# A change to a kernel

A Trainium2 kernel in Tile for eight cores. Each change is traced through the code before it is run; then its result is given, and at the end why.

## The inputs

From the reference program:

~~~python
D_MODEL = 2048
BATCH = 1
SEQ = 256
DEPTH = 2
CHUNK = 64
N_META = 16
D_FF = 4 * D_MODEL
MIX_WIDTH = D_MODEL
POOL_WIDTH = MIX_WIDTH // 2
POOL_WINDOWS = (2, 4, 8, 16)
POOL_GROUP = POOL_WIDTH // len(POOL_WINDOWS)
SSM_WIDTH = MIX_WIDTH - POOL_WIDTH
SSM_GROUP_CH = 16
SSM_GROUPS = SSM_WIDTH // SSM_GROUP_CH
SSM_STATE = 64
DT_MIN = 0.001
DT_MAX = 0.1
HEAD_DIM = 128
N_HEADS = D_MODEL // HEAD_DIM
N_KV_HEADS = 4
KV_GROUP = N_HEADS // N_KV_HEADS
IDX_HEADS = 16
IDX_DIM = 64
ROPE_THETA = 500000.0
ROPE_FRAC = 4
TOPK_MAX = 256
Q_BLOCK = 128
EPS = 1e-6
N_EVEN = (DEPTH + 1) // 2
N_ODD = DEPTH // 2
Q_W = N_HEADS * HEAD_DIM
KV_W = N_KV_HEADS * HEAD_DIM
IQ_W = IDX_HEADS * IDX_DIM
C_IN_WIDTH = Q_W + 2 * KV_W + IQ_W + IDX_DIM + IDX_HEADS
kernel_name = 'hybrid_pool_s5_dsa_block'
_drawn_inputs = setup_float32
def setup_float32(seed: int = 0) -> dict:
    key = jax.random.key(0)
    ks = jax.random.split(key, 24)
    f32 = jnp.float32
    def nrm(k, shape, s):
        return jax.random.normal(k, shape, f32) * s
    n_idx = jnp.arange(SSM_STATE, dtype=f32)
    return {
        'x': nrm(ks[0], (BATCH, SEQ, D_MODEL), 1.0),
        'meta': nrm(ks[1], (N_META, D_MODEL), 1.0),
        'norm_g': 1.0 + nrm(ks[2], (DEPTH, 4, D_MODEL), 0.02),
        'ab_w_in': nrm(ks[3], (N_EVEN, D_MODEL, MIX_WIDTH), D_MODEL ** -0.5),
        'pool_w': nrm(ks[4], (N_EVEN, len(POOL_WINDOWS), POOL_GROUP, POOL_GROUP), POOL_GROUP ** -0.5),
        'pool_scale': 1.0 + nrm(ks[5], (N_EVEN, POOL_WIDTH), 0.02),
        's5_lambda_re': -0.5 + nrm(ks[6], (N_EVEN, SSM_GROUPS, SSM_STATE), 0.01),
        's5_lambda_im': math.pi * n_idx + nrm(ks[7], (N_EVEN, SSM_GROUPS, SSM_STATE), 0.01),
        's5_log_dt': jax.random.uniform(ks[8], (N_EVEN, SSM_GROUPS), f32, math.log(DT_MIN), math.log(DT_MAX)),
        's5_b_re': nrm(ks[9], (N_EVEN, SSM_GROUPS, SSM_STATE, SSM_GROUP_CH), (2.0 * SSM_GROUP_CH) ** -0.5),
        's5_b_im': nrm(ks[10], (N_EVEN, SSM_GROUPS, SSM_STATE, SSM_GROUP_CH), (2.0 * SSM_GROUP_CH) ** -0.5),
        's5_c_re': nrm(ks[11], (N_EVEN, SSM_GROUPS, SSM_GROUP_CH, SSM_STATE), (2.0 * SSM_STATE) ** -0.5),
        's5_c_im': nrm(ks[12], (N_EVEN, SSM_GROUPS, SSM_GROUP_CH, SSM_STATE), (2.0 * SSM_STATE) ** -0.5),
        's5_d': nrm(ks[13], (N_EVEN, SSM_GROUPS, SSM_GROUP_CH), 1.0),
        's5_w_glu': nrm(ks[14], (N_EVEN, SSM_WIDTH, SSM_WIDTH), SSM_WIDTH ** -0.5),
        'ab_w_out': nrm(ks[15], (N_EVEN, MIX_WIDTH, D_MODEL), MIX_WIDTH ** -0.5),
        'c_w_in': nrm(ks[16], (N_ODD, D_MODEL, C_IN_WIDTH), D_MODEL ** -0.5),
        'c_w_out': nrm(ks[17], (N_ODD, Q_W, D_MODEL), Q_W ** -0.5),
        'mlp_w1': nrm(ks[18], (DEPTH, D_MODEL, D_FF), D_MODEL ** -0.5),
        'mlp_w2': nrm(ks[19], (DEPTH, D_FF, D_MODEL), D_FF ** -0.5),
    }
def setup_float32(seed=0):
    import zlib
    import numpy as np
    out = dict(_drawn_inputs(seed))
    spreads = {}
    factors = {}
    for name, (base, spread) in spreads.items():
        noise = np.random.default_rng([zlib.crc32(name.encode()), seed]).standard_normal(out[name].shape)
        drawn = base * np.exp(spread * noise) if base else spread * noise
        out[name] = __import__('jax').numpy.asarray(drawn.astype(out[name].dtype))
    for name, factor in factors.items():
        out[name] = (out[name] * factor).astype(out[name].dtype)
    return out
def setup_inputs():
    return {k: jnp.asarray(v).astype(jnp.bfloat16) for k, v in setup_float32(0).items()}
~~~

## The kernel

This version passes the check below. Parts that the changes do not touch are left out, as marked.

~~~python
import math
import numpy as np
import ml_dtypes
from concourse import mybir
import concourse.bass as bass
AF = mybir.ActivationFunctionType
OP = mybir.AluOpType
AX = mybir.AxisListType
bf = mybir.dt.bfloat16
hf = mybir.dt.float16
f32 = mybir.dt.float32
ALL = ("core_a", "core_b", "hbm")
G8 = [list(range(8))]
NB = ml_dtypes.bfloat16
T, TX, NM, KT = 272, 256, 16, 16
EPS = 1e-6
NC = 68
L = 4
def input_shard_spec():
    return {
        "x": (None, ALL, None),
        "meta": (ALL, None),
# ... lines 23 to 37 left out
def exch_pos():
    pos = []
    for h in range(2):
        for r in range(8):
            pos.append(2 * r + h)
            pos += [16 + 32 * r + 16 * h + j for j in range(16)]
    return np.array(pos)
def constants():
    pos = exch_pos()
    ident = np.eye(128, dtype=np.float32)
    p128 = np.zeros((128, 128), np.float32)
    for m in range(16):
# ... lines 50 to 57 left out
    for d in (128, 64):
# ... lines 59 to 66 left out
        tabs += [np.tile(c, (128 // d, 1)), np.tile(s, (128 // d, 1))]
    cb = np.concatenate([ident, p128, p64], axis=1).astype(NB)
    ct = np.concatenate(tabs, axis=1).astype(np.float16)
    idx = np.concatenate([np.arange(L + 1), L * np.arange(NC)]).astype(np.float32)
    cf = np.tile(idx[None, :], (128, 1)).astype(np.float32)
# ... lines 72 to 90 left out
    for h in range(2):
        for p in range(128):
            sl[p, h, 16 * h + p % 16] = 1
    return cb, ct, cf, pg.reshape(512, 3 * T).astype(np.float16), al.reshape(256, T), sl.reshape(128, 64)
def kernel(tc, ins, outs):
    from contextlib import ExitStack
    with ExitStack() as st:
        _kernel(tc, ins, outs, st)
def _kernel(tc, ins, outs, st):
    nc = tc.nc
    V, S, P, PE, SP = nc.vector, nc.scalar, nc.gpsimd, nc.tensor, nc.sync
# ... lines 102 to 107 left out
    def ps(dt=f32):
        cnt[0] += 1
        return pp.tile([128, 512 if dt == f32 else 1024], dt, name=f"ps{cnt[0]}", tag="ps")
    early = tc.sbuf_pool(name="early", bufs=1)
    cur = [early.__enter__()]
    def sb(shape, dt, name, tag=None):
        return cur[0].tile(shape, dt, name=name, tag=tag or name)
    def keep(shape, dt, name):
        return pool.tile(shape, dt, name=name)
    def mm(out, l, r, start, stop, **k):
        PE.matmul(out, l, r, start=start, stop=stop, **k)
    fz = pool.tile([128, 512], hf, name="fz")
    fbank = fp.tile([128, 512], f32, name="fbank")
    def fill(n):
        for _ in range(n):
            PE.matmul(fbank[:], fz[:, 0:128], fz[:], start=True, stop=True)
    tog = [0]
    def evac(out, in_):
        tog[0] += 1
        if tog[0] % 2:
            V.tensor_copy(out, in_)
        else:
            S.copy(out, in_)
    cb_n, ct_n, cf_n, pg_n, al_n, sl_n = constants()
    cb_d = nc.inline_tensor(cb_n, name="k_cb")
    ct_d = nc.inline_tensor(ct_n, name="k_ct")
    cf_d = nc.inline_tensor(cf_n, name="k_cf")
    pg_d = nc.inline_tensor(pg_n, name="k_pg")
    al_d = nc.inline_tensor(al_n, name="k_al")
    sl_d = nc.inline_tensor(sl_n, name="k_sl")
    pid = SP.partition_id()
    cb = keep([128, cb_n.shape[1]], bf, "cb")
    ctb = keep([128, 4 * T], hf, "ctb")
    w1t = keep([128, KT, 1024], bf, "w1t")
    w2t = keep([128, 8, 2048], bf, "w2t")
    xown = w2t[0:34, 3, :]
    ws = w2t[:, 4, :].rearrange("p (k c) -> p k c", k=KT)
    wp = w2t[:, 5:7, :].rearrange("p a b -> p (a b)").rearrange("p (k c) -> p k c", k=KT)
    wg = w2t[:, 7, 0:1024].rearrange("p (k c) -> p k c", k=8)
    pw = w2t[:, 7, 1024:1280].rearrange("p (k c) -> p k c", k=2)
    cf = sb([128, L + 1 + NC], f32, "cf")
    ngraw = keep([128, 128], bf, "ngraw")
    lamraw = sb([8, 128], bf, "lamraw")
    ldt = sb([128, 4], bf, "ldt")
    braw = sb([128, 2, 4, 16], bf, "braw")
    craw = sb([128, 2, 2, 64], bf, "craw")
    S.dma_start(out=xown[0:32, :], in_=ins["x"][0])
    S.dma_start(out=xown[32:34, :], in_=ins["meta"][:, :])
    S.dma_start(out=cb[:, 0:128], in_=cb_d[:, 0:128])
    S.dma_start(out=cf[:], in_=cf_d[:, :])
    ldv = ins["s5_log_dt"].rearrange("o (j e) -> o e j", e=2)
    for e in range(2):
        P.dma_start(out=ldt[64 * e : 64 * e + 64, :], in_=ldv[:, e, :].to_broadcast([64, 4]))
    for ri, b in enumerate(("s5_b_re", "s5_b_im")):
        P.dma_start(out=braw[:, ri, :, :], in_=ins[b][0].rearrange("(j e) n c -> (e n) j c", e=2))
    SP.dma_start(out=lamraw[0:4, :], in_=ins["s5_lambda_re"].rearrange("o (j e) n -> (o j) (e n)", e=2))
    SP.dma_start(out=lamraw[4:8, :], in_=ins["s5_lambda_im"].rearrange("o (j e) n -> (o j) (e n)", e=2))
    SP.dma_start(out=ngraw[:], in_=ins["norm_g"].rearrange("l i (k p) -> (l i k) p", p=128))
    wiv = ins["ab_w_in"][0].rearrange("(k p) c -> p k c", p=128)
    for ks in (slice(0, 8), slice(8, 16)):
        SP.dma_start(out=ws[:, ks, :], in_=wiv[:, ks, bass.ds(pid * 128 + 1024, 128)])
        if ks.start == 0:
            for ri, c in enumerate(("s5_c_re", "s5_c_im")):
                SP.dma_start(out=craw[:, ri, 0, :], in_=ins[c][0].rearrange("g c n -> (g c) n"))
    dcol = sb([128, 1], bf, "dcol")
    SP.dma_start(out=dcol[:], in_=ins["s5_d"].rearrange("o g c -> (g c) o"))
    pscol = sb([128, 1], bf, "pscol")
    SP.dma_start(out=pscol[:], in_=ins["pool_scale"].rearrange("o c -> c o"))
    pgt = sb([128, 3, T], hf, "pgt")
    wo = keep([128, 2, 2048], bf, "wo")
    gate_t = keep([1, 128], hf, "gate_t")
    ngate = [0]
    def gate(ap):
        i = ngate[0]
        ngate[0] += 1
        w = 2 if ap.dtype == f32 else 1
        o = gate_t[0:1, 2 * i : 2 * i + w]
        SP.dma_start(out=o.bitcast(ap.dtype) if ap.dtype != hf else o, in_=ap)
    loads = []
    def pump(ap, n=1):
        if loads:
            gate(ap)
        for _ in range(n):
            if loads:
                loads.pop(0)()
    def add(out, in_):
        loads.append(lambda: SP.dma_start(out=out, in_=in_))
    def load_w1(l):
        v = ins["mlp_w1"][l].rearrange("(k p) c -> p k c", p=128)
        for q in range(8):
            add(w1t[:, 2 * q : 2 * q + 2, :], v[:, 2 * q : 2 * q + 2, :])
    def load_w2(l):
        v = ins["mlp_w2"][l].rearrange("(k p) c -> p k c", p=128)
        for q in range(8):
            add(w2t[:, q, :], v[:, q, :])
    ident = cb[:, 0:128]
    p128 = cb[:, 128:256]
    p64 = cb[:, 256:384]
# ... lines 206 to 209 left out
    rsb2 = keep([128, 2, 8, KT * 17], hf, "rsb2")
    rsb = [rsb2[:, h] for h in range(2)]
    agb2 = keep([128, 8, 2, KT * 17], hf, "agb2")
    agb = [agb2[:, :, h, :] for h in range(2)]
    rsc = [rsb2[:, h, :, 0 : KT * 16] for h in range(2)]
    rbuf2 = keep([128, 8, 2, 17], f32, "rbuf2")
    rbuf = [rbuf2[:, :, h, :] for h in range(2)]
    scb = keep([128, 2, T], f32, "scb")
    mbuf = keep([128, 2, T], bf, "mbuf")
    obuf = [agb2[:].bitcast(bf).rearrange("p a h b -> p (a h b)")[:, 2048 * h : 2048 * h + 2048] for h in range(2)]
    shared = [t[:] for t in [ybuf, rsb2, scb, mbuf, agb2, rbuf2]]
    cc = st.enter_context(tc.collective(replica_groups=G8, shared_outs=shared, sems=44))
    sem = iter(cc.sems)
    def a2a(out, in_, pat="R p S f -> S p R f", later=None):
        s = next(sem)
        inc = cc.remote_dma_broadcast_einops(out, in_, remote_sem=s, rearrange=pat)
        if later is None:
            cc.wait_inc(s, inc, acquire=[out])
        else:
            later.append((s, inc, out))
    def gather(out, in_, pat="R p f -> S p R f"):
        s = next(sem)
        inc = cc.remote_dma_broadcast_einops(out, in_, remote_sem=s, repeat=pat)
        cc.wait_inc(s, inc, acquire=[out])
# ... lines 234 to 241 left out
    V.memset(mean1[:], 1.0 / 2048)
    wexp = sb([128, 2, L, 4, 2, 16], hf, "wexp")
    V.memset(wexp[:], 0.0)
    kl = sb([128, L, 128], hf, "kl")
    V.memset(kl[:], 0.0)
    caexp = sb([128, 2, L + 1, 4, 2, 16], hf, "caexp")
    P.memset(caexp[:], 0.0)
    identh = keep([128, 128], hf, "identh")
    ident32 = keep([32, 32], f32, "ident32")
    V.tensor_copy(identh[:], ident)
    V.tensor_copy(ident32[:], ident[0:32, 0:32])
    ops_ = ps(bf)
    for k in range(KT):
        PE.transpose(ops_[:, k * 34 : k * 34 + 34], xown[:, k * 128 : k * 128 + 128], ident[0:34, 0:34])
    lps = ps(bf)
    PE.transpose(lps[:, 0:8], lamraw[:], ident[0:8, 0:8])
    gps = ps(bf)
    PE.transpose(gps[:, 0:128], ngraw[:], ident)
    fill(4)
    lam = sb([128, 2, 4], f32, "lam")
# ... lines 262 to 265 left out
    V.tensor_tensor(
        marg[:],
        dl[:, 0, :].unsqueeze(2).to_broadcast([128, 4, L + 1]),
        cf[:, 0 : L + 1].unsqueeze(1).to_broadcast([128, 4, L + 1]),
        op=OP.mult,
    )
# ... lines 272 to 275 left out
    MAGIC = 1.5 * 2**23
    def turns(eng, lo, n, tag):
        a_ = sb([128, 2, 4, n], f32, f"ang{tag}")
        eng.tensor_tensor(
            a_[:, 1],
            dlp[:].unsqueeze(2).to_broadcast([128, 4, n]),
            cf[:, lo : lo + n].unsqueeze(1).to_broadcast([128, 4, n]),
            op=OP.mult,
        )
        eng.tensor_scalar(a_[:, 0], a_[:, 1], 0.25, None, op0=OP.add)
        yield a_
        r_ = sb([128, 2, 4, n], f32, f"rnd{tag}")
        eng.tensor_scalar(r_[:], a_[:], MAGIC, MAGIC, op0=OP.add, op1=OP.subtract)
        eng.tensor_tensor(a_[:], a_[:], r_[:], op=OP.subtract)
        yield a_
# ... lines 291 to 305 left out
    for h in range(2):
        V.tensor_tensor(
            xs[:, h, :, 1:17], xx[:, h], g0[:, 0].unsqueeze(2).to_broadcast([128, KT, 16]), op=OP.mult
        )
        gather(agb[h], xs[:, h].rearrange("p k j -> p (k j)"))
    sqx = sb([128, 2, KT, 17], bf, "sqx")
    S.activation(sqx[:, :, :, 1:17], xx, AF.Square)
    S.activation(sqx[:, :, :, 0], xm, AF.Square)
    S.copy(craw[:, :, 1, :], craw[:, :, 0, :])
    angb = next(big)
    xms = ps()
    for k in range(KT):
        mm(xms[:, 0:34], mean1[:], sqx[:, :, k, :], k == 0, k == KT - 1)
    xr = sb([128, 2, 17], f32, "xr")
    S.activation(xr[:].rearrange("p h j -> p (h j)"), xms[:, 0:34], AF.Sqrt, bias=epsc[:])
    cps = ps(bf)
    for ri in range(2):
        PE.transpose(cps[:, ri * 128 : ri * 128 + 128], craw[:, ri].rearrange("p d n -> p (d n)"), ident)
    tcnt = [0]
    def tt(a, b, op, shape=(128, 4), eng=None, dt_=f32):
        tcnt[0] += 1
        o = sb(list(shape), dt_, f"tt{tcnt[0]}")
        (eng or V).tensor_tensor(o[:], a, b, op=op)
        return o
    sq2 = tt(lam[:], lam[:], OP.mult, (128, 2, 4))
    den = tt(sq2[:, 0], sq2[:, 1], OP.add)
    V.reciprocal(den[:], den[:])
    lamd = tt(lam[:], den[:].unsqueeze(1).to_broadcast([128, 2, 4]), OP.mult, (128, 2, 4))
    pw2 = sb([128, 2, 4, L + 1], f32, "pw2")
    V.tensor_tensor(pw2[:], mag[:].unsqueeze(1).to_broadcast([128, 2, 4, L + 1]), trig[:], op=OP.mult)
    pw_re, pw_im = pw2[:, 0], pw2[:, 1]
    z2 = sb([128, 2, 4], f32, "z2")
    V.tensor_scalar(z2[:, 0], pw2[:, 0, :, 1], 1.0, None, op0=OP.subtract)
    V.tensor_copy(z2[:, 1], pw2[:, 1, :, 1])
    fa = tt(z2[:], lamd[:, 0].unsqueeze(1).to_broadcast([128, 2, 4]), OP.mult, (128, 2, 4))
    fb = tt(z2[:], lamd[:, 1].unsqueeze(1).to_broadcast([128, 2, 4]), OP.mult, (128, 2, 4))
    fre = tt(fa[:, 0], fb[:, 1], OP.add)
    fim = tt(fa[:, 1], fb[:, 0], OP.subtract)
    V.reciprocal(xr[:], xr[:])
    gather(rbuf2[:].rearrange("p r h j -> p r (h j)"), xr[:].rearrange("p h j -> p (h j)"))
    B4 = (128, 2, 4, 16)
    bx = tt(braw[:], fre[:].unsqueeze(1).unsqueeze(3).to_broadcast(list(B4)), OP.mult, B4)
    by = tt(braw[:], fim[:].unsqueeze(1).unsqueeze(3).to_broadcast(list(B4)), OP.mult, B4)
    bre = tt(bx[:, 0], by[:, 1], OP.subtract, (128, 4, 16))
    bim = tt(bx[:, 1], by[:, 0], OP.add, (128, 4, 16))
    def powers(t, n):
        return t[:, :, 0:n].rearrange("p j k -> p k j").unsqueeze(3).to_broadcast([128, n, 4, 16])
    def over_k(t, n):
        return t.unsqueeze(1).to_broadcast([128, n, 4, 16])
    gate(xr[0:1, 0, 0:1])
    SP.dma_start(out=wp, in_=wiv[:, :, bass.ds((pid // 2) * 256, 256)])
    SP.dma_start(out=cb[:, 128:], in_=cb_d[:, 128:])
    SP.dma_start(out=ctb[:], in_=ct_d[:, :])
    SP.dma_start(out=pgt[:].rearrange("p a b -> p (a b)"), in_=pg_d[bass.ds((pid // 2) * 128, 128), :])
    SP.dma_start(out=pw, in_=ins["pool_w"][0, 0].rearrange("(k p) c -> p k c", p=128))
    SP.dma_start(out=wg, in_=ins["s5_w_glu"][0].rearrange("(k p) c -> p k c", p=128))
    for i in range(2):
        SP.dma_start(out=wo[:, i, :], in_=ins["ab_w_out"][0][bass.ds(pid * 128 + 1024 * i, 128), :])
    load_w1(0)
    load_w2(0)
    for _ in range(1):
        loads.pop(0)()
    dec = sb([128, 2, 4, NC], f32, "dec")
    for i in range(2):
        P.tensor_copy(dec[:, i], mag[:, :, L : L + 1].to_broadcast([128, 4, NC]))
    P.memset(dec[:, :, :, 0], 0.0)
    cn = sb([128, 2, 4, 16], f32, "cn")
    cpv = cps[:, 0:256].rearrange("p (i j e c) -> p i j e c", i=2, j=4, e=2)
    for e in range(2):
        r = slice(64 * e, 64 * e + 64)
        S.copy(cn[r, 0], cpv[r, 0, :, e, :])
        S.mul(cn[r, 1], cpv[r, 1, :, e, :], -1.0)
    trigb = sb([128, 2, 4, NC], f32, "trigb")
    S.activation(trigb[:], angb[:], AF.Sin, scale=6.283185)
    S.activation(warm[:, 0:1], epsc[0:1, :], AF.Gelu_apprx_tanh)
    hres = keep([128, 2, KT, 17], f32, "hres")
    S.copy(hres[:, :, :, 1:17], xx)
    S.copy(hres[:, :, :, 0], xm)
    C4 = (128, L + 1, 4, 16)
    q1 = tt(powers(pw_re, L + 1), over_k(cn[:, 0], L + 1), OP.mult, C4, P)
    q2 = tt(powers(pw_im, L + 1), over_k(cn[:, 1], L + 1), OP.mult, C4, P)
    q3 = tt(powers(pw_re, L + 1), over_k(cn[:, 1], L + 1), OP.mult, C4, P)
    q4 = tt(powers(pw_im, L + 1), over_k(cn[:, 0], L + 1), OP.mult, C4, P)
    for e in range(2):
        r = slice(64 * e, 64 * e + 64)
        P.tensor_tensor(caexp[r, 0, :, :, e, :], q1[r], q2[r], op=OP.add)
        P.tensor_tensor(caexp[r, 1, :, :, e, :], q3[r], q4[r], op=OP.subtract)
    W4 = (128, L, 4, 16)
    m1 = tt(powers(pw_re, L), over_k(bre[:], L), OP.mult, W4)
    m2 = tt(powers(pw_im, L), over_k(bim[:], L), OP.mult, W4)
    m3 = tt(powers(pw_re, L), over_k(bim[:], L), OP.mult, W4)
    m4 = tt(powers(pw_im, L), over_k(bre[:], L), OP.mult, W4)
    for e in range(2):
        r = slice(64 * e, 64 * e + 64)
        V.tensor_tensor(wexp[r, 0, :, :, e, :], m1[r], m2[r], op=OP.subtract)
        V.tensor_tensor(wexp[r, 1, :, :, e, :], m3[r], m4[r], op=OP.add)
    cs16 = sb([128, 2, 4, NC], hf, "cs16")
    S.copy(cs16[:], trigb[:])
    dcf = sb([128, 1], f32, "dcf")
    V.tensor_copy(dcf[:], dcol[:])
    pscf = sb([128, 1], f32, "pscf")
    V.tensor_copy(pscf[:], pscol[:])
    av = [agb[h].rearrange("p r (k j) -> p r k j", k=KT) for h in range(2)]
    fill(6)
    ups = ps()
    for h in range(2):
        for k in range(KT):
            mm(ups[:, 136 * h : 136 * h + 136], ws[:, k, :], av[h][:, :, k, :], k == 0, k == KT - 1)
    wl = sb([128, 2, L, 128], hf, "wl")
    wps = ps(hf)
    for ri in range(2):
        for k in range(L):
            o = (ri * L + k) * 128
            PE.transpose(wps[:, o : o + 128], wexp[:, ri, k].rearrange("p j e c -> p (j e c)"), identh[:])
    us = sb([128, NC, L], hf, "us")
    usf = us[:].rearrange("p c s -> p (c s)")
    def to_natural(dst, h):
        m_ = dst[:, 0:16].rearrange("p (r h) -> p h r", h=2)[:, h]
        x_ = dst[:, 16:T].rearrange("p (r h j) -> p h r j", r=8, h=2)[:, h]
        return m_, x_
    for h in range(2):
        m_, x_ = to_natural(usf, h)
        uv = ups[:, 136 * h : 136 * h + 136].rearrange("p (r j) -> p r j", r=8)
        V.tensor_tensor(m_, uv[:, :, 0], rbuf[h][:, :, 0], op=OP.mult)
        V.tensor_tensor(x_, uv[:, :, 1:17], rbuf[h][:, :, 1:17], op=OP.mult)
    V.tensor_copy(wl[:, 0].rearrange("p k m -> p (k m)"), wps[:, 0:512])
    S.copy(wl[:, 1].rearrange("p k m -> p (k m)"), wps[:, 512:1024])
    gsc = sb([128, 2, 4, NC], hf, "gsc")
    cosr, sinr = trigb[:, 0], trigb[:, 1]
    sps = []
    for j in range(4):
        s_ = ps()
        sps.append(s_)
        for ri in range(2):
            for s in range(L):
                mm(
                    s_[:, ri * NC : (ri + 1) * NC],
                    wl[32 * j : 32 * j + 32, ri, L - 1 - s, :],
                    us[32 * j : 32 * j + 32, :, s],
                    s == 0,
                    s == L - 1,
                    tile_position=(32 * j, 0),
                )
    kps = ps()
    for j in range(4):
        for ri in range(2):
            mm(
                kps[32 * j : 32 * j + 32, 0 : L * 32],
                wexp[:, ri, 0, j].rearrange("p e c -> p (e c)"),
                caexp[:, ri, 0:L, j].rearrange("p k e c -> p k (e c)"),
                ri == 0,
                ri == 1,
                tile_position=(0, 32 * j),
            )
    for j in range(4):
        r = slice(32 * j, 32 * j + 32)
        S.copy(kl[r, :, 32 * j : 32 * j + 32], kps[r, 0 : L * 32].rearrange("p (k m) -> p k m", k=L))
    upT = sb([128, 2, 2, 136], hf, "upT")
    ups2 = []
    for c in range(2):
        tp = ps()
        ups2.append(tp)
        for h in range(2):
            for k in range(KT):
                mm(tp[:, 136 * h : 136 * h + 136], wp[:, k, c * 128 : c * 128 + 128], av[h][:, :, k, :], k == 0, k == KT - 1)
    wrot = sb([128, 2, 4, NC], f32, "wrot")
    for j in range(4):
        v = sps[j][:, 0 : 2 * NC].rearrange("p (i c) -> p i c", i=2)
        t1 = wk.tile([128, 2, NC], f32, name="t1")
        t2 = wk.tile([128, 2, NC], f32, name="t2")
        V.tensor_tensor(t1[:], v, cosr[:, j, :].unsqueeze(1).to_broadcast([128, 2, NC]), op=OP.mult)
        V.tensor_tensor(t2[:], v, sinr[:, j, :].unsqueeze(1).to_broadcast([128, 2, NC]), op=OP.mult)
        V.tensor_tensor(wrot[:, 0, j, :], t1[:, 0, :], t2[:, 1, :], op=OP.add)
        V.tensor_tensor(wrot[:, 1, j, :], t1[:, 1, :], t2[:, 0, :], op=OP.subtract)
    V.tensor_tensor_scan(
        gsc[:].rearrange("p i j c -> p (i j c)"),
        dec[:].rearrange("p i j c -> p (i j c)"),
        wrot[:].rearrange("p i j c -> p (i j c)"),
        0.0,
        op0=OP.mult,
        op1=OP.add,
    )
    V.scalar_tensor_tensor(kl[:, 0, :], ident, dcf[:, 0:1], kl[:, 0, :], op0=OP.mult, op1=OP.add)
    hst = sb([128, 2, 4, NC], hf, "hst")
    u1 = sb([128, 2, 4, NC], hf, "u1")
    u2 = sb([128, 2, 4, NC], hf, "u2")
    V.tensor_tensor(u1[:], gsc[:], cs16[:, 0].unsqueeze(1).to_broadcast([128, 2, 4, NC]), op=OP.mult)
    V.tensor_tensor(u2[:], gsc[:], cs16[:, 1].unsqueeze(1).to_broadcast([128, 2, 4, NC]), op=OP.mult)
    V.tensor_tensor(hst[:, 0], u1[:, 0], u2[:, 1], op=OP.subtract)
    V.tensor_tensor(hst[:, 1], u1[:, 1], u2[:, 0], op=OP.add)
    yps = ps()
    yv = yps[:, 0:T].rearrange("p (c s) -> p c s", s=L)
    for lag in range(L):
        mm(yv[:, :, lag:L], kl[:, lag, :], us[:, :, 0 : L - lag], lag == 0, False, skip_group_check=True)
    for s in range(L):
        for j in range(4):
            for ri in range(2):
                mm(
                    yv[32 * j : 32 * j + 32, 1:NC, s],
                    caexp[:, ri, s + 1, j].rearrange("p e c -> p (e c)"),
                    hst[:, ri, j, 0 : NC - 1],
                    False,
                    s == L - 1 and ri == 1,
                    tile_position=(0, 32 * j),
                    skip_group_check=True,
                )
    ysend = sb([128, 2, 8, 17], hf, "ysend")
    for h in range(2):
        m_, x_ = to_natural(yps, h)
        S.activation(ysend[:, h, :, 0], m_, AF.Gelu_apprx_tanh)
        S.activation(ysend[:, h, :, 1:17], x_, AF.Gelu_apprx_tanh)
    gather(ybuf[:], ysend[:].rearrange("p h r j -> p (h r j)"))
    pump(ysend[0:1, 0, 0, 0:1], 6)
    for c in range(2):
        tp = ups2[c]
        for h in range(2):
            V.tensor_tensor(
                upT[:, c, h, :].rearrange("p (r j) -> p r j", r=8),
                tp[:, 136 * h : 136 * h + 136].rearrange("p (r j) -> p r j", r=8),
                rbuf[h],
                op=OP.mult,
            )
    utok = sb([128, 3, 256], hf, "utok")
    tp = ps(hf)
    for c in range(2):
        uf = upT[:, c].rearrange("p h n -> p (h n)")
        for t, n in ((0, 128), (1, 128), (2, 16)):
            PE.transpose(tp[0:n, 256 * t + 128 * c : 256 * t + 128 * c + 128], uf[:, 128 * t : 128 * t + n], identh[:])
    S.copy(utok[:, 0:2, :].rearrange("p a b -> p (a b)"), tp[:, 0:512])
    S.copy(utok[0:16, 2, :], tp[0:16, 512:768])
    fill(3)
    diff = sb([128, 2, T], hf, "diff")
    for c in range(2):
        tp = ps()
        cs = slice(c * 128, c * 128 + 128)
        mm(tp[:, 0:T], utok[:, 0, cs], pgt[:, 0, :], True, False)
        mm(tp[:, 0:T], utok[:, 1, cs], pgt[:, 1, :], False, False)
        mm(tp[:, 0:T], utok[0:16, 2, cs], pgt[0:16, 2, :], False, True)
        evac(diff[:, c, :], tp[:, 0:T])
    fill(3)
    tp = ps()
    for c in range(2):
        mm(tp[:, 0:T], pw[:, c, :], diff[:, c, :], c == 0, c == 1)
    ypool = sb([128, T], hf, "ypool")
    V.tensor_scalar(ypool[:], tp[:, 0:T], pscf[:, 0:1], None, op0=OP.mult)
    yhalf = sb([128, T], hf, "yhalf")
    V.tensor_scalar(yhalf[:], ysend[:].rearrange("p h r j -> p (h r j)"), 0.5, None, op0=OP.mult)
    fill(5)
    zps = ps()
    for r in range(8):
        mm(zps[:, 0:T], wg[:, r, :], ybuf[:, r, :], r == 0, r == 7)
    th = sb([128, T], hf, "th")
    S.activation(th[:], zps[:, 0:T], AF.Tanh, scale=0.5)
    yg = sb([128, T], hf, "yg")
    V.scalar_tensor_tensor(yg[:], th[:], 1.0, yhalf[:], op0=OP.add, op1=OP.mult)
    S.activation(warm[:, 1:2], epsc[0:1, :], AF.Sqrt)
    def run(main, *sides):
        sides = list(sides)
        n = 0
        for _ in main:
            n += 1
            for it in sides:
                if n >= it[0]:
                    next(it[1], None)
        for it in sides:
            for _ in it[1]:
                pass
    def groups(n, g):
        return [(i, min(g, n - i)) for i in range(0, n, g)]
    def project(h, nt, kts, lhs, rhs, recv, tag, pumps=(), cuts=(KT,)):
        n = 8 * nt
        c0, later = 0, []
        send = wk.tile([128, 8, KT, nt], hf, name=f"send{tag}", tag="send")
        for m0, g in groups(KT, 512 // n):
            t_ = ps()
            for i in range(g):
                for k in range(kts):
                    mm(t_[:, i * n : (i + 1) * n], lhs(k, m0 + i), rhs(k), k == 0, k == kts - 1)
                if i < g - 1:
                    yield
# ... lines 586 to 589 left out
            if m0 in pumps:
                pump(send[0:1, 0, m0, 0:1], pumps[m0])
            if m0 + g in cuts:
                c1 = m0 + g
# ... lines 594 to 604 left out
    def gains(l, gi):
        return gT[:, l, gi, :].unsqueeze(2)
    def rsqrt(src, nt, tag):
        r_ = wk.tile([128, nt], f32, name=f"r{tag}", tag="r", bufs=4)
        S.activation(r_[:], src, AF.Sqrt, bias=epsc[:])
        V.reciprocal(r_[:], r_[:])
        return r_
    def residual(
        h, nt, recv, l, gi, res, hn, tag, nxt=None, out=None, rout=None, pads=2, lp=(0, 0), cuts=(KT,), gcuts=(KT,)
    ):
        S3 = [128, KT, nt]
        def parts(c):
            return [(a, b, [128, b - a, nt]) for a, b in zip((0,) + tuple(c), c)]
        if nxt:
            gg = wk.tile([128, KT], f32, name=f"gg{tag}", tag="gg")
            V.tensor_tensor(gg[:], gT[:, l, gi, :], gT[:, nxt[0], nxt[1], :], op=OP.mult)
            rg = wk.tile(S3, f32, name=f"rg{tag}", tag="rg")
            V.tensor_tensor(rg[:], res, gains(*nxt).to_broadcast(S3), op=OP.mult)
        yield
        sq = wk.tile(S3, bf, name=f"sq{tag}", tag="sq")
        mg = wk.tile(S3, f32, name=f"mg{tag}", tag="mg")
        if nxt:
            mgg = wk.tile(S3, f32, name=f"mgg{tag}", tag="mgg")
        for a, b, sh in parts(cuts):
            mp = ps()
            mv = mp[:, 0 : (b - a) * nt].rearrange("p (k j) -> p k j", j=nt)
            for r in range(8):
                mm(mp[:, 0 : (b - a) * nt], ident, recv[:, r, a * nt : b * nt], r == 0, r == 7)
            S.activation(sq[:, a:b], mv, AF.Square)
            if nxt:
                V.tensor_tensor(mgg[:, a:b], mv, gg[:, a:b].unsqueeze(2).to_broadcast(sh), op=OP.mult)
            if b < KT:
                V.tensor_tensor(mg[:, a:b], mv, gains(l, gi)[:, a:b].to_broadcast(sh), op=OP.mult)
                yield
        V.tensor_tensor(mg[:, a:b], mv, gains(l, gi)[:, a:b].to_broadcast(sh), op=OP.mult)
        yield
        t_ = ps()
        for k in range(KT):
            mm(t_[:, 0:nt], mean1[:], sq[:, k, :], k == 0, k == KT - 1)
        r_ = rsqrt(t_[:, 0:nt], nt, tag)
        if nxt:
            a_ = wk.tile(S3, hf, name=f"as{tag}", tag="as")
            for a, b, sh in parts(gcuts):
                V.tensor_tensor(mgg[:, a:b], mgg[:, a:b], r_[:].unsqueeze(1).to_broadcast(sh), op=OP.mult)
                V.tensor_tensor(a_[:, a:b], mgg[:, a:b], rg[:, a:b], op=OP.add)
                gather(out[:, :, a * nt : b * nt], a_[:, a:b].rearrange("p k j -> p (k j)"))
            if lp[0]:
                pump(a_[0:1, KT - 1, 0:1], lp[0])
            yield
            gcuts = (KT,)
        for a, b, sh in parts(gcuts):
            V.tensor_tensor(mg[:, a:b], mg[:, a:b], r_[:].unsqueeze(1).to_broadcast(sh), op=OP.mult)
            V.tensor_tensor(hn[:, a:b], mg[:, a:b], res[:, a:b], op=OP.add)
        if nxt:
            sq = wk.tile(S3, bf, name=f"sr{tag}", tag="sq")
            S.activation(sq[:], hn, AF.Square)
        yield
        for _ in range(pads):
            yield
        if nxt:
            t_ = ps()
            for k in range(KT):
                mm(t_[:, 0:nt], mean1[:], sq[:, k, :], k == 0, k == KT - 1)
            r_ = rsqrt(t_[:, 0:nt], nt, tag + "r")
            gather(rout, r_[:])
            last[0] = r_[0:1, 0:1]
            yield
    def mlp_up(h, nt, src, rb, f_, tag, pumps=(), cuts=(0, KT)):
        n = 8 * nt
        v = src.rearrange("p r (k j) -> p r k j", k=KT)
        for m0, g in groups(8, 512 // n):
            t_ = ps()
            for a, b in zip(cuts, cuts[1:]) if m0 == 0 else [(0, KT)]:
                for i in range(g):
                    for k in range(a, b):
                        m = m0 + i
                        mm(
                            t_[:, i * n : (i + 1) * n],
                            w1t[:, k, m * 128 : m * 128 + 128],
                            v[:, :, k, :],
                            k == 0 and (i == 0 or m0 > 0 or len(cuts) == 2),
                            k == KT - 1,
                            skip_group_check=True,
                        )
                    if i < g - 1 and b == KT:
                        yield
            rl = wk.tile([128, g * n], hf, name=f"rl{tag}{m0}", tag="rl", bufs=3)
            S.activation(rl[:], t_[:, 0 : g * n], AF.Relu)
            rv = rl[:].rearrange("p (m r j) -> p m r j", m=g, r=8)
            V.tensor_tensor(rv, rv, rb.unsqueeze(1).to_broadcast([128, g, 8, nt]), op=OP.mult)
            V.tensor_tensor(f_[:, m0 : m0 + g, :].rearrange("p m n -> p (m n)"), rl[:], rl[:], op=OP.mult)
            if m0 in pumps:
                pump(f_[0:1, m0, 0:1], pumps[m0])
            yield
    def mlp_down(h, nt, f_, recv, tag, pumps=(), cuts=(KT,)):
        return project(
            h, nt, 8, lambda k, m: w2t[:, k, m * 128 : m * 128 + 128], lambda k: f_[:, k, :], recv, tag, pumps, cuts
        )
    def each(*gens):
        for g in gens:
            yield from g
    def drain(*gens):
        run(each(*gens))
    def chains(a, b):
        next(a)
        fill(1)
        next(a)
        fill(2)
        next(a)
        fill(2)
        next(b), next(a)
        fill(2)
        next(b), next(b)
        fill(3)
    def after_r(n):
        pump(last[0], n)
        yield
    w0 = []
    for h in range(2):
        hs = slice(136 * h, 136 * h + 136)
        srcs = (ypool, yg)
        w0.append(
            project(
                h, 17, 2, lambda k, m: wo[:, k, m * 128 : m * 128 + 128], lambda k, hs=hs: srcs[k][:, hs], rsb[h],
                f"a{h}", ({}, {15: 1})[h], ((9, KT), (KT,))[h],
            )
        )
    hs0 = [keep([128, KT, 17], f32, f"h0{h}") for h in range(2)]
    hs1 = [keep([128, KT, 17], f32, f"h1{h}") for h in range(2)]
    rs = [
        residual(h, 17, rsb[h], 0, 1, hres[:, h], hs0[h][:], f"b{h}", (0, 2), agb[h], rbuf[h], 0, ((1, 0), (0, 0))[h],
            cuts=((9, KT), (KT,))[h], gcuts=((8, KT), (KT,))[h]) for h in range(2)
    ]
    next(rs[0]), next(rs[1])
    drain(*w0)
    early.__exit__(None, None, None)
    cur[0] = st.enter_context(tc.sbuf_pool(name="late", bufs=1, reuse_waits="tile"))
    cw = ins["c_w_in"][0].rearrange("(k p) c -> p k c", p=128)
    cqi = sb([128, KT, 128], bf, "cqi")
    cki = sb([128, KT, 2, 64], bf, "cki")
    cwi = sb([128, KT, 16], bf, "cwi")
    cq = sb([128, KT, 256], bf, "cq")
    ckv = sb([128, KT, 2, 128], bf, "ckv")
    alt = sb([32, T], f32, "alt")
    cwo = sb([128, 2, 2048], bf, "cwo")
    half_k = [slice(0, 8), slice(8, 16)]
    for ks in half_k:
        add(cqi[:, ks], cw[:, ks, bass.ds(pid * 128 + 3072, 128)])
    add(cki[:, :, 0, :], cw[:, :, 4096:4160])
    add(cwi[:], cw[:, :, 4160:4176])
    for i in range(2):
        for ks in half_k:
            add(ckv[:, ks, i, :], cw[:, ks, bass.ds((pid // 2) * 128 + 2048 + 512 * i, 128)])
    for ks in half_k:
        add(cq[:, ks], cw[:, ks, bass.ds(pid * 256, 256)])
    sel = sb([128, 2, 32], f32, "sel")
    add(sel[:].rearrange("p a b -> p (a b)"), sl_d[:, :])
    add(alt[:], al_d[bass.ds(pid * 32, 32), :])
    for k in range(2):
        add(cwo[:, k, :], ins["c_w_out"][0, k * 128 : k * 128 + 128, :])
    load_w1(1)
    load_w2(1)
    ff = [wk.tile([128, 8, 136], hf, name=f"f0{h}", tag="f") for h in range(2)]
    chains(*rs)
    run(
        each(*[mlp_up(h, 17, agb[h], rbuf[h], ff[h], f"e{h}", (), ((0, 8, KT), (0, KT))[h]) for h in range(2)]),
        (1, rs[0]),
        (3, each(rs[1], after_r(15))),
    )
    rs = [
        residual(h, 17, rsb[h], 0, 3, hs0[h][:], hs1[h][:], f"g{h}", (1, 0), agb[h], rbuf[h], 3) for h in range(2)
    ]
    next(rs[0]), next(rs[1])
    drain(mlp_down(0, 17, ff[0], rsb[0], "f0"))
    V.tensor_copy(cki[:, :, 1, :], cki[:, :, 0, :])
    run(mlp_down(1, 17, ff[1], rsb[1], "f1", {0: 2}), (6, rs[0]))
    def proj(h, w, meta, t_=None):
        t_ = t_ or ps()
        lo = 0 if meta else 1
        n = 8 * (17 - lo)
        for k in range(KT):
            mm(t_[:, 0:n], w(k), av[h][:, :, k, lo:17], k == 0, k == KT - 1)
        return t_[:, 0:n].rearrange("p (r j) -> p r j", r=8)
    def rope(dst, src, perm, ct, st_, n, tag, mid=None):
        t_ = ps()
        mm(t_[:, 0 : 8 * n], perm, src, True, True)
        a_ = wk.tile([128, 8, n], hf, name=f"ro{tag}", tag=f"ro{n}")
        b_ = wk.tile([128, 8, n], hf, name=f"rb{tag}", tag=f"rb{n}")
        V.tensor_tensor(a_[:], src, ct, op=OP.mult)
        if mid:
            mid()
        V.tensor_tensor(b_[:], t_[:, 0 : 8 * n].rearrange("p (r j) -> p r j", r=8), st_, op=OP.mult)
        V.tensor_tensor(dst, a_[:], b_[:], op=OP.add)
    kiT = sb([128, 2, 8, 17], hf, "kiT")
    qiT = sb([128, 2, 8, 16], hf, "qiT")
# ... lines 800 to 803 left out
    raw17 = lambda n_: wk.tile([128, 8, 17], hf, name=n_, tag="raw17", bufs=3)
    raw16 = lambda n_: wk.tile([128, 8, 16], hf, name=n_, tag="raw16", bufs=3)
    def indexer(h):
        t_ = proj(h, lambda k: cki[:, k].rearrange("p a b -> p (a b)"), True)
        xk = raw17(f"xki{h}")
        V.tensor_tensor(xk[:], t_, rbuf[h], op=OP.mult)
        yield
        t_ = proj(h, lambda k: cqi[:, k, :], False)
        xq = raw16(f"xqi{h}")
        S.copy(xq[:], t_)
        rope(kiT[:, h], xk[:], p64, c64[:, h], s64[:, h], 17, f"ki{h}")
        yield
        t_ = ps()
        for k in range(KT):
            mm(t_[0:16, 0:128], cwi[:, k, :], av[h][:, :, k, 1:17], k == 0, k == KT - 1)
        wt = wk.tile([16, 128], hf, name=f"wt{h}", tag="wt")
        S.copy(wt[:], t_[0:16, 0:128])
        if h == 1:
            relus(0)
# ... lines 823 to 827 left out
        t_ = ps(hf)
        PE.transpose(t_[:, 0:16], wt[:], identh[0:16, 0:16])
        S.copy(wi[:, h, :], t_[:, 0:16])
        yield
    def keys(h):
        t_ = proj(h, lambda k: ckv[:, k, 0, :], True)
        x_ = raw17(f"xk{h}")
        V.tensor_tensor(x_[:], t_, rbuf[h], op=OP.mult)
        yield
        t_ = proj(h, lambda k: ckv[:, k, 1, :], True)
        V.tensor_tensor(vT[:, h], t_, rbuf[h], op=OP.mult)
        rope(kT[:, h], x_[:], p128, c128[:, h], s128[:, h], 17, f"k{h}")
        yield
    sc = 128 ** -0.5
    def queries(h):
        xs_ = []
        for e in range(2):
            t_ = proj(h, lambda k: cq[:, k, e * 128 : e * 128 + 128], False)
            x_ = raw16(f"xq{h}{e}")
            V.scalar_tensor_tensor(x_[:], t_, sc, rbuf[h][:, :, 1:17], op0=OP.mult, op1=OP.mult)
            xs_.append(x_)
            yield
        for e in range(2):
            rope(qT[:, e, h], xs_[e][:], p128, c128[:, h, :, 1:17], s128[:, h, :, 1:17], 16, f"q{h}{e}")
        yield
# ... lines 853 to 857 left out
    def relus(h):
        for e in (1, 0):
            t_ = ps()
            r = slice(64 * e, 64 * e + 64)
            mm(t_[:, 0:T], qiT[r, h].rearrange("p r j -> p (r j)"), kif[r, :], True, True, tile_position=(64 * e, 0))
            x_ = wk.tile([128, T], f32, name=f"sr{h}{e}", tag=f"sr{e}")
            if e:
                S.activation(x_[:], t_[:, 0:T], AF.Relu)
                rl[h, 1] = x_
            else:
                rl[h, 0] = (x_, t_)
    def heads(h):
        V.tensor_copy(wsel[:, h, :], wi[:, h, bass.ds(pv * 2, 2)])
    def first_head(h):
        x_, t_ = rl[h, 0]
        V.tensor_scalar(x_[:], t_[:, 0:T], 0.0, wsel[:, h, 0:1], op0=OP.max, op1=OP.mult)
    def scores(h):
        x0, x1 = rl[h, 0][0][:], rl[h, 1][:]
        if h:
            V.scalar_tensor_tensor(scs[:, h, :], x1, wsel[:, h, 1:2], x0, op0=OP.mult, op1=OP.add)
        else:
            P.tensor_scalar(x1, x1, wsel[:, h, 1:2], None, op0=OP.mult)
            P.tensor_tensor(scs[:, h, :], x1, x0, op=OP.add)
    run(each(indexer(0), keys(0), queries(0)), (2, each(rs[1], after_r(4))))
    heads(0)
    drain(indexer(1))
# ... lines 884 to 888 left out
    a2a(scb[:].rearrange("p h f -> p (h f)"), scs[:].rearrange("p h f -> p (h f)"), "R (S p) f -> S (R p) f")
    pump(scs[0:1, 1, 0:1], 6)
    def best():
        t_ = ps()
        mm(t_[0:32, 0:T], ident32[0:32, 0:32], alt[:], True, False)
        fill(2)
        for h in range(2):
            mm(t_[0:32, 0:T], sel[:, h, :], scb[:, h, :], False, h == 1)
        work = sb([32, T], f32, "work")
        cur_ = t_[0:32, 0:T]
        for i in range(8):
            m8 = wk.tile([32, 8], f32, name="m8")
# ... lines 901 to 907 left out
        for h in range(2):
            gather(mbuf[:, h, :], mask[16 * h : 16 * h + 16, :], "R p f -> S (R p) f")
        pump(mask[0:1, 0:1], 4)
        yield
    oT = [sb([128, 2, 128], hf, f"oT{h}") for h in range(2)]
    kf = kT[:].rearrange("p h r j -> p (h r j)")
    HE = [(h, e) for h in range(2) for e in range(2)]
    lg = {}
    def logits(h):
        for e in range(2):
            t_ = ps()
            lg[h, e] = t_
            mm(t_[:, 0:T], qT[:, e, h].rearrange("p r j -> p (r j)"), kf, True, False)
        yield
    def queries1():
# ... lines 923 to 933 left out
        for e in range(2):
# ... lines 935 to 937 left out
            a_ = wk.tile([128, 8, 16], hf, name=f"ro1{e}", tag="ro16")
            b_ = wk.tile([128, 8, 16], hf, name=f"rb1{e}", tag="rb16")
# ... lines 940 to 967 left out
    for _ in range(2):
# ... lines 969 to 978 left out
    for h, e in HE:
        nm = wk.tile([128, 1], f32, name=f"nm{h}{e}", tag="nm", bufs=4)
        V.tensor_reduce(nm[:], lg[h, e][:, 0:T], axis=AX.X, op=OP.max, negate=True)
        pr = wk.tile([128, T], hf, name=f"pr{h}{e}", tag="pr", bufs=4)
        sm = wk.tile([128, 1], f32, name=f"sm{h}{e}", tag="sm", bufs=4)
# ... lines 984 to 989 left out
    for h, e in HE:
# ... lines 991 to 993 left out
        pts[h, e] = (tp, wk.tile([68, 4, 128], hf, name=f"pt{h}{e}", tag="pt", bufs=4))
    def weighted(h):
        for e in range(2):
            tp, pt = pts[h, e]
            (V.tensor_copy, S.copy)[e](pt[:].rearrange("p i d -> p (i d)"), tp[0:68, 0:512])
        for e in range(2):
            t_ = ps()
            for i in range(4):
                mm(t_[:, 0:128], vtok[:, i, :], pts[h, e][1][:, i, :], i == 0, i == 3)
            (V.tensor_copy, S.copy)[e](oT[h][:, e, :], t_[:, 0:128])
        yield
    def c_out(h):
        return project(h, 16, 2, lambda k, m: cwo[:, k, m * 128 : m * 128 + 128], lambda k: oT[h][:, k, :], rsc[h], f"k{h}", (), ((8, KT), (KT,))[h])
    drain(weighted(0))
    rs = rs2
# ... lines 1009 to 1011 left out
    ff = [wk.tile([128, 8, 128], hf, name=f"f1{h}", tag="f") for h in range(2)]
# ... lines 1013 to 1018 left out
    def finish(h):
        hb = wk.tile([128, KT, 16], bf, name=f"hb{h}", tag="hb")
# ... lines 1021 to 1024 left out
        ot = wk.tile([16, 2048], bf, name=f"ot{h}", tag="send")
# ... lines 1026 to 1053 left out
~~~

## The check

Each version is built for the chip and then run in the instruction-level simulator with its race detector on. The run must end, and the outputs must be finite and agree with the reference within bounds. A version can fail by a data race, a semaphore race, a deadlock, NaN or inf, wrong values, a read of memory that it has not written, or a refusal by the build. The simulator fills memory that was never written with NaN and refuses most reads of bytes that still belong to an earlier tile. Tile gives a tile its slot at its first write; tiles of one tag take their slots in the order in which the code first writes them, while other ready work may be reordered; a deadlock over slots is found when the kernel is built.

## Change 1, to the kernel above

~~~diff
--- before.py
+++ after.py
@@ -154,10 +154,10 @@
     S.dma_start(out=xown[0:32, :], in_=ins["x"][0])
     S.dma_start(out=xown[32:34, :], in_=ins["meta"][:, :])
     S.dma_start(out=cb[:, 0:128], in_=cb_d[:, 0:128])
-    S.dma_start(out=cf[:], in_=cf_d[:, :])
     ldv = ins["s5_log_dt"].rearrange("o (j e) -> o e j", e=2)
     for e in range(2):
         P.dma_start(out=ldt[64 * e : 64 * e + 64, :], in_=ldv[:, e, :].to_broadcast([64, 4]))
+    P.dma_start(out=cf[:], in_=cf_d[:, :])
     for ri, b in enumerate(("s5_b_re", "s5_b_im")):
         P.dma_start(out=braw[:, ri, :, :], in_=ins[b][0].rearrange("(j e) n c -> (e n) j c", e=2))
     SP.dma_start(out=lamraw[0:4, :], in_=ins["s5_lambda_re"].rearrange("o (j e) n -> (o j) (e n)", e=2))
@@ -341,13 +341,13 @@
     fb = tt(z2[:], lamd[:, 1].unsqueeze(1).to_broadcast([128, 2, 4]), OP.mult, (128, 2, 4))
     fre = tt(fa[:, 0], fb[:, 1], OP.add)
     fim = tt(fa[:, 1], fb[:, 0], OP.subtract)
-    V.reciprocal(xr[:], xr[:])
-    gather(rbuf2[:].rearrange("p r h j -> p r (h j)"), xr[:].rearrange("p h j -> p (h j)"))
     B4 = (128, 2, 4, 16)
     bx = tt(braw[:], fre[:].unsqueeze(1).unsqueeze(3).to_broadcast(list(B4)), OP.mult, B4)
     by = tt(braw[:], fim[:].unsqueeze(1).unsqueeze(3).to_broadcast(list(B4)), OP.mult, B4)
     bre = tt(bx[:, 0], by[:, 1], OP.subtract, (128, 4, 16))
     bim = tt(bx[:, 1], by[:, 0], OP.add, (128, 4, 16))
+    V.reciprocal(xr[:], xr[:])
+    gather(rbuf2[:].rearrange("p r h j -> p r (h j)"), xr[:].rearrange("p h j -> p (h j)"))
     def powers(t, n):
         return t[:, :, 0:n].rearrange("p j k -> p k j").unsqueeze(3).to_broadcast([128, n, 4, 16])
     def over_k(t, n):
@@ -363,7 +363,7 @@
         SP.dma_start(out=wo[:, i, :], in_=ins["ab_w_out"][0][bass.ds(pid * 128 + 1024 * i, 128), :])
     load_w1(0)
     load_w2(0)
-    for _ in range(1):
+    for _ in range(2):
         loads.pop(0)()
     dec = sb([128, 2, 4, NC], f32, "dec")
     for i in range(2):
@@ -403,6 +403,8 @@
     S.copy(cs16[:], trigb[:])
     dcf = sb([128, 1], f32, "dcf")
     V.tensor_copy(dcf[:], dcol[:])
+    dd = sb([128, 128], hf, "dd")
+    V.tensor_scalar(dd[:], ident, dcf[:, 0:1], None, op0=OP.mult)
     pscf = sb([128, 1], f32, "pscf")
     V.tensor_copy(pscf[:], pscol[:])
     av = [agb[h].rearrange("p r (k j) -> p r k j", k=KT) for h in range(2)]
@@ -412,11 +414,11 @@
         for k in range(KT):
             mm(ups[:, 136 * h : 136 * h + 136], ws[:, k, :], av[h][:, :, k, :], k == 0, k == KT - 1)
     wl = sb([128, 2, L, 128], hf, "wl")
-    wps = ps(hf)
+    wps = [ps(hf), ps(hf)]
     for ri in range(2):
         for k in range(L):
-            o = (ri * L + k) * 128
-            PE.transpose(wps[:, o : o + 128], wexp[:, ri, k].rearrange("p j e c -> p (j e c)"), identh[:])
+            o = k * 128
+            PE.transpose(wps[ri][:, o : o + 128], wexp[:, ri, k].rearrange("p j e c -> p (j e c)"), identh[:])
     us = sb([128, NC, L], hf, "us")
     usf = us[:].rearrange("p c s -> p (c s)")
     def to_natural(dst, h):
@@ -428,8 +430,8 @@
         uv = ups[:, 136 * h : 136 * h + 136].rearrange("p (r j) -> p r j", r=8)
         V.tensor_tensor(m_, uv[:, :, 0], rbuf[h][:, :, 0], op=OP.mult)
         V.tensor_tensor(x_, uv[:, :, 1:17], rbuf[h][:, :, 1:17], op=OP.mult)
-    V.tensor_copy(wl[:, 0].rearrange("p k m -> p (k m)"), wps[:, 0:512])
-    S.copy(wl[:, 1].rearrange("p k m -> p (k m)"), wps[:, 512:1024])
+    V.tensor_copy(wl[:, 0].rearrange("p k m -> p (k m)"), wps[0][:, 0:512])
+    S.copy(wl[:, 1].rearrange("p k m -> p (k m)"), wps[1][:, 0:512])
     gsc = sb([128, 2, 4, NC], hf, "gsc")
     cosr, sinr = trigb[:, 0], trigb[:, 1]
     sps = []
@@ -485,7 +487,6 @@
         op0=OP.mult,
         op1=OP.add,
     )
-    V.scalar_tensor_tensor(kl[:, 0, :], ident, dcf[:, 0:1], kl[:, 0, :], op0=OP.mult, op1=OP.add)
     hst = sb([128, 2, 4, NC], hf, "hst")
     u1 = sb([128, 2, 4, NC], hf, "u1")
     u2 = sb([128, 2, 4, NC], hf, "u2")
@@ -495,8 +496,9 @@
     V.tensor_tensor(hst[:, 1], u1[:, 1], u2[:, 0], op=OP.add)
     yps = ps()
     yv = yps[:, 0:T].rearrange("p (c s) -> p c s", s=L)
+    mm(yv, dd[:], us[:], True, False, skip_group_check=True)
     for lag in range(L):
-        mm(yv[:, :, lag:L], kl[:, lag, :], us[:, :, 0 : L - lag], lag == 0, False, skip_group_check=True)
+        mm(yv[:, :, lag:L], kl[:, lag, :], us[:, :, 0 : L - lag], False, False, skip_group_check=True)
     for s in range(L):
         for j in range(4):
             for ri in range(2):
@@ -515,7 +517,7 @@
         S.activation(ysend[:, h, :, 0], m_, AF.Gelu_apprx_tanh)
         S.activation(ysend[:, h, :, 1:17], x_, AF.Gelu_apprx_tanh)
     gather(ybuf[:], ysend[:].rearrange("p h r j -> p (h r j)"))
-    pump(ysend[0:1, 0, 0, 0:1], 6)
+    pump(ysend[0:1, 0, 0, 0:1], 4)
     for c in range(2):
         tp = ups2[c]
         for h in range(2):
@@ -732,7 +734,7 @@
     hs0 = [keep([128, KT, 17], f32, f"h0{h}") for h in range(2)]
     hs1 = [keep([128, KT, 17], f32, f"h1{h}") for h in range(2)]
     rs = [
-        residual(h, 17, rsb[h], 0, 1, hres[:, h], hs0[h][:], f"b{h}", (0, 2), agb[h], rbuf[h], 0, ((1, 0), (0, 0))[h],
+        residual(h, 17, rsb[h], 0, 1, hres[:, h], hs0[h][:], f"b{h}", (0, 2), agb[h], rbuf[h], 0, ((1, 0), (2, 0))[h],
             cuts=((9, KT), (KT,))[h], gcuts=((8, KT), (KT,))[h]) for h in range(2)
     ]
     next(rs[0]), next(rs[1])
@@ -769,7 +771,7 @@
     run(
         each(*[mlp_up(h, 17, agb[h], rbuf[h], ff[h], f"e{h}", (), ((0, 8, KT), (0, KT))[h]) for h in range(2)]),
         (1, rs[0]),
-        (3, each(rs[1], after_r(15))),
+        (3, each(rs[1], after_r(14))),
     )
     rs = [
         residual(h, 17, rsb[h], 0, 3, hs0[h][:], hs1[h][:], f"g{h}", (1, 0), agb[h], rbuf[h], 3) for h in range(2)
~~~

### Trace

1. Hunks in order.
 (a) The `cf` load moves from the S queue to the P queue, after the two `ldt` loads.
 (b) `V.reciprocal(xr[:], xr[:])` and the gather into `rbuf2` move below `bim`.
 (c) The loads popped up front go from 1 to 2.
 (d) A new early tile `dd` [128,128] fp16 is made from `ident` and `dcf`.
 (e) `wps` becomes two tiles of tag "ps", indexed by `ri`, with `o = k * 128`; the two evacuations follow.
 (f) The `scalar_tensor_tensor` into `kl[:, 0, :]` is removed.
 (g) A matmul of `dd` and `us` opens the `yps` group, and every lag matmul has start False.
 (h) Pump counts change: 6 to 4 at `ysend`, lp (0,0) to (2,0) for `rs[1]`, `after_r(15)` to `after_r(14)`.

2. `cf`. Its writer is now `P.dma_start(out=cf[:], in_=cf_d[:, :])`, fp32 to fp32, covering all 5 + 68 columns. Could a reader come first? The first printed readers are the `marg` multiply and `turns`, both below the load in program order, and the tile is tracked. The P queue may issue DRAM-to-SBUF DMAs, and the neighbouring `ldt` and `braw` loads write other tiles. The effect is on timing only.

3. `xr`. The Sqrt writes `xr`, then the reciprocal, the gather and `gate(xr[0:1, 0, 0:1])` follow. Does any moved-over line read `xr`? `bx`, `by`, `bre` and `bim` read `braw`, `fre` and `fim` only. The gate still follows the reciprocal. Does the semaphore order shift? `next(sem)` is called for `agb[0]`, `agb[1]`, `rbuf2`, then `ybuf`, as before. The first printed read of `rbuf` is in the `us` loop, well below. Closed.

4. Load counts. `load_w1(0)` gives entries 1 to 8, `load_w2(0)` entries 9 to 16, and the late adds start at 17. Old pops: 1, +6 = 7, +1 in `project` at m0 = 15 = 8, +1 in `rs[0]` = 9, +15 = 24. New pops: 2, +4 = 6, +1 = 7, +1 in `rs[0]` = 8, +2 in `rs[1]` = 10, +14 = 24. The totals match.

5. Could `mlp_up` be emitted before the eighth w1 chunk? Before `chains`, only 7 are issued. For `rs[0]`, with cuts (9, KT), the first `next(a)` in `chains` ends after the part 0..9, the second after the part 9..16, and the third does the mean, gathers and `pump(..., 1)`: entry 8, `w1t[:, 14:16, :]`. For `rs[1]`, with cuts (KT,), the first `next(b)` ends after its merge, and the second gathers and pumps 2: entries 9 and 10, `w2t` rows 0 and 1. All of `chains` precedes the `run(each(*[mlp_up...` call, so every w1 chunk is written in program order before it is read.

6. `mlp_down` needs entries 11 to 16. `after_r(14)` follows `rs[1]` within the side generator, and `run` drains its sides before returning, so 24 entries are out before `drain(mlp_down(0...` begins. Entries 17 to 24 are `cqi` twice, `cki`, `cwi` and `ckv` four times, as before; `V.tensor_copy(cki[:, :, 1, :], ...)` comes later. Chunks 3 to 7 of w2 overwrite `xown`, `ws`, `wp`, `wg` and `pw`; all printed readers of those views precede them in program order, on the same tracked tile.

7. The added gate in `rs[1]` reads `a_[0:1, KT - 1, 0:1]`, one fp16 value, written by the add just above. It takes one more pair of columns in `gate_t`, which has 64 pairs; printed pumps and gates use far fewer. Can SP block for ever there? The value needs `recv` of half 1, sent by `project` before `chains`, and no load queued behind the gate on SP feeds it. Closed.

8. `wps`. Each tile is fp16 with 1024 columns, one 2 KiB bank. `wps[0]` gets k = 0 at 0:128, k = 1 at 128:256, and k = 3 at 384:512; `wps[1]` likewise. The copies read 0:512 of each, all written. V and S now read separate banks, which removes the shared-bank serialization.

9. Does the extra slot of tag "ps" close a cycle? The `pp` buffer count is on a left-out line; with `fbank` holding one bank, at most seven can exist. First writes run: `ups`, `wps[0]`, `wps[1]`, `sps` 0 to 3, `kps`, `ups2` 0 and 1, `yps`. `ups` is freed by the four `us` multiplies, and `wps` by the two copies, both inputs of the `sps` matmuls. So at `ups2[1]` the live set is 4 + 1 + 2 = 7, with `ups` and both `wps` finished, exactly as in the old order. `yps` needs one freed: `kps` goes by the `kl` copies and `sps` by the rotation, neither of which needs `yps`. At `wps[1]`, older tiles such as `cps` or `ops_` may still be live, but their printed readers (`cn` copies, `hres` copies) depend on nothing later on PE. No cycle is visible.

10. `dd`. `dcol` is loaded, then `V.tensor_copy(dcf[:], dcol[:])`, then the `tensor_scalar` reads `ident` and `dcf`. The adjacent same-engine read after write is covered by Tile's semaphores. Both inputs start at partition 0, so no cross-quadrant pair arises. All 128 columns are written, with zeros off the diagonal. Values `s5_d` near 1 are bf16 and ordinarily fit fp16 without loss. The tile costs 256 bytes per partition, a small growth.

11. The `yps` group. `mm(yv, dd[:], us[:], True, False, ...)` writes [128, 68, 4] = 272 columns over four quadrants. The Trainium skill says a `first_mm` matmul clears the bank's bits and overwrites, and that matmuls without it add where bits are set. Lag 0 then adds to all 272, lag 1 to columns s = 1..3, lag 3 to s = 3 only; the state matmuls add to 1:NC. Is `us` complete? 0:16 and 16:272 are filled for both halves. A diagonal stationary equals its transpose, so the term is d[m] · u[m], the value formerly folded into `kl`.

12. The removed block. It read and wrote `kl` on V, after the S copies. What orders `kl` for PE now? The lag matmul reads `kl[:, lag, :]` directly, so the tracked dependence is on the V memset and the four `S.copy` blocks. No other printed reader needed the diagonal added. The two operands of the new matmul are both fp16.

13. Weighing. No fault is found. The riskiest access is the `w1t` read for k = 14, 15 in `mlp_up`, since its load is now issued only in `rs[0]`; the third `next(a)` in `chains` closes it. The second risk is the extra "ps" slot, closed by the order of releases in step 9, with the buffer count unseen. The forecast is a pass.

Verdict before the run: it passes the check (chance of passing: 90 in 100).

### Result

The version passed the check.

## Why change 1 passed

A near version read memory that it had not written, or went out of bounds:

~~~text
concourse.bass_interp.WorkerFailure: Worker process crashed during simulation: 1 (exit code 1), 2 (exit code 1), 3 (exit code 1), 4 (exit code 1), 5 (exit code 1), 6 (exit code 1), 7 (exit code 1), 8 (exit code 1)
Worker 1 raised RuntimeError: Attempt to read data for sbuf tensor cq_780 (id: 116) accessed memory that's potentially conflicting with
- sqx_231 (line 114, id: 48)
~~~

From that version to this one:

~~~diff
--- before.py
+++ after.py
@@ -735,5 +735,5 @@
     hs1 = [keep([128, KT, 17], f32, f"h1{h}") for h in range(2)]
     rs = [
-        residual(h, 17, rsb[h], 0, 1, hres[:, h], hs0[h][:], f"b{h}", (0, 2), agb[h], rbuf[h], 0, ((1, 0), (0, 0))[h],
+        residual(h, 17, rsb[h], 0, 1, hres[:, h], hs0[h][:], f"b{h}", (0, 2), agb[h], rbuf[h], 0, ((1, 0), (2, 0))[h],
             cuts=((9, KT), (KT,))[h], gcuts=((8, KT), (KT,))[h]) for h in range(2)
     ]
@@ -772,5 +772,5 @@
         each(*[mlp_up(h, 17, agb[h], rbuf[h], ff[h], f"e{h}", (), ((0, 8, KT), (0, KT))[h]) for h in range(2)]),
         (1, rs[0]),
-        (3, each(rs[1], after_r(15))),
+        (3, each(rs[1], after_r(14))),
     )
     rs = [
~~~

The load queue is popped by count, so every pop must come before, in program order, the read of what it loads. That rule comes from the code: `pump` issues whatever `loads.pop(0)` yields.

Entries 1 to 16 are the two layer-0 weights. Then come `cqi` (17, 18), `cki` 19, `cwi` 20, `ckv` (21 to 24) and `cq` (25, 26). Change 1 pops 2 + 4 + 1 + 1 + 2 + 14 = 24 by the end of `after_r(14)`, as the old kernel did with 1 + 6 + 1 + 1 + 15. `mlp_down(1, ..., {0: 2})` then issues both `cq` halves before `queries(0)`.

The near version kept `((1, 0), (0, 0))` and `after_r(15)`: 2 + 4 + 1 + 1 + 15 = 23. Its `{0: 2}` issued 24 and 25, leaving `cq[:, 8:16]` for `after_r(4)`. In `run(each(indexer(0), keys(0), queries(0)), (2, each(rs[1], after_r(4))))` the side steps once per yield from the second; `rs[1]` spends its seven remaining yields on main yields 2 to 8, so `after_r(4)` runs only at main yield 9, the last. `queries(0)` reads `cq` before yields 7 and 8. The message names exactly `cq` over old `sqx` bytes. No range is printed, but by the count `cq[:, 8:16]` is the only part of `cq` not yet written at that read.

On a chip. No chip run of this version is shown, and a pass in the simulator leaves that open.

The trace in hindsight. The forecast was right. Step 4 decided it: "The totals match" at 24, which recounts correctly. It did not follow the queue on to entries 25 and 26, so the read of `cq` by `queries(0)`, where the near version broke, went unnamed; step 13 called the `w1t` read riskiest.

False: step 10, "Values `s5_d` near 1". `s5_d` is `nrm(ks[13], ..., 1.0)`, mean 0 and spread 1; the fp16 conclusion survives.

Step 9 rested on the unprinted buffer count of `pp` and on a guess about what `ops_` feeds; the pass settles the slot doubt for the build. Step 7's doubt, a gate holding SP for ever, is settled in the simulator.

To carry over. When a change shifts pops between the stages of a counted load queue, recount the cumulative pops at each later read in program order, including tiles loaded several stages further on, not just the weights next to the edit.
